# A change to a kernel

A Trainium2 kernel in Tile. Each change is traced through the code before it is run; then its result is given, and at the end why.

## The inputs

From the reference program:

~~~python
D_MODEL = 1024
BATCH = 1
SEQ = 256
DEPTH = 1
HEAD_DIM = 64
SB_HEADS = 6
NSA_HEADS = 6
NSA_KV_GROUPS = 2
NSA_GROUP = NSA_HEADS // NSA_KV_GROUPS
MEM_HEADS = 4
MEM_TOKENS = 256
N_BRANCHES = 3
SB_W = SB_HEADS * HEAD_DIM
NSA_W = NSA_HEADS * HEAD_DIM
NSA_KV_W = NSA_KV_GROUPS * HEAD_DIM
MEM_W = MEM_HEADS * HEAD_DIM
IN_WIDTHS = (SB_W, SB_W, SB_W, NSA_W, 6 * NSA_KV_W, NSA_HEADS * 3, MEM_W, N_BRANCHES * D_MODEL)
IN_DIM = sum(IN_WIDTHS)
SB_Q_BLOCK = 128
NSA_Q_BLOCK = 64
CMP_LEN = 32
CMP_STRIDE = 16
SEL_BLOCK = 64
N_SELECT = 16
WINDOW = 512
FORCED_SCORE = 1e4
PEER_HEADS = 8
PEER_N_KEYS = 128
PEER_N_EXPERTS = PEER_N_KEYS * PEER_N_KEYS
PEER_QUERY_DIM = 256
PEER_TOPK = 16
PEER_T_BLOCK = 32
RMS_EPS = 1e-6
NEG_INF = -1e30
kernel_name = 'hybrid_sb_nsa_mem_peer_block'
_drawn_inputs = setup_inputs
def setup_inputs(seed: int = 0) -> dict:
    key = jax.random.key(seed)
    ks = jax.random.split(key, 24)
    f32 = jnp.float32
    L, D = DEPTH, D_MODEL
    half = PEER_QUERY_DIM // 2
    def nrm(k, shape, scale):
        return jax.random.normal(k, shape, f32) * scale
    return {
        'x': nrm(ks[0], (BATCH, SEQ, D), 1.0),
        'mem': nrm(ks[1], (BATCH, MEM_TOKENS, D), 1.0),
        'mix_norm_g': 1.0 + nrm(ks[2], (L, D), 0.02),
        'mem_norm_g': 1.0 + nrm(ks[3], (L, D), 0.02),
        'w_in': nrm(ks[4], (L, D, IN_DIM), D ** -0.5),
        'b_merge': nrm(ks[5], (L, N_BRANCHES * D), 0.02),
        'cmp_pe_k': nrm(ks[6], (L, CMP_LEN, HEAD_DIM), 0.02),
        'cmp_pe_v': nrm(ks[7], (L, CMP_LEN, HEAD_DIM), 0.02),
        'cmp_w_k': nrm(ks[8], (L, CMP_LEN, HEAD_DIM, HEAD_DIM), (CMP_LEN * HEAD_DIM) ** -0.5),
        'cmp_w_v': nrm(ks[9], (L, CMP_LEN, HEAD_DIM, HEAD_DIM), (CMP_LEN * HEAD_DIM) ** -0.5),
        'w_mem_kv': nrm(ks[10], (L, D, 2 * MEM_W), D ** -0.5),
        'w_sb_br': nrm(ks[11], (L, SB_W, D), SB_W ** -0.5),
        'w_nsa_br': nrm(ks[12], (L, NSA_W, D), NSA_W ** -0.5),
        'w_mem_br': nrm(ks[13], (L, MEM_W, D), MEM_W ** -0.5),
        'w_out': nrm(ks[14], (L, D, D), D ** -0.5),
        'ffn_norm_g': 1.0 + nrm(ks[15], (L, D), 0.02),
        'peer_w_q': nrm(ks[16], (L, D, PEER_HEADS * PEER_QUERY_DIM), D ** -0.5),
        'peer_subkeys': nrm(ks[17], (L, PEER_HEADS, 2, PEER_N_KEYS, half), half ** -0.5),
        'peer_u': nrm(ks[18], (L, PEER_N_EXPERTS, D), D ** -0.5),
        'peer_v': nrm(ks[19], (L, PEER_N_EXPERTS, D), 0.3),
        'final_norm_g': 1.0 + nrm(ks[20], (D,), 0.02),
    }
def setup_inputs(seed=0):
    import zlib
    import numpy as np
    out = dict(_drawn_inputs(seed))
    spreads = {}
    factors = {'mix_norm_g': 3.171,
     'mem_norm_g': 8.0,
     'b_merge': 6.228,
     'cmp_pe_k': 64.0,
     'cmp_pe_v': 38.474,
     'ffn_norm_g': 18.704,
     'final_norm_g': 8.7}
    for name, (base, spread) in spreads.items():
        noise = np.random.default_rng([zlib.crc32(name.encode()), seed]).standard_normal(out[name].shape)
        drawn = base * np.exp(spread * noise) if base else spread * noise
        out[name] = __import__('jax').numpy.asarray(drawn.astype(out[name].dtype))
    for name, factor in factors.items():
        out[name] = (out[name] * factor).astype(out[name].dtype)
    return out
~~~

## The kernel

This version passes the check below. Parts that the changes do not touch are left out, as marked.

~~~python
from contextlib import ExitStack
import numpy as np
import concourse.bass as bass
import concourse.tile as tile
from concourse import mybir
from concourse._compat import with_exitstack
from concourse.masks import make_identity
F32 = mybir.dt.float32
F32R = mybir.dt.float32r
BF = mybir.dt.bfloat16
F16 = mybir.dt.float16
I32 = mybir.dt.int32
U32 = mybir.dt.uint32
AF = mybir.ActivationFunctionType
OP = mybir.AluOpType
AX = mybir.AxisListType
PSUM = bass.MemoryType.PSUM
T = 256
D = 1024
NEG = -1e30
EPS = 1e-6
SLOPES = [float(np.float32(2.0 ** (-8.0 * (h + 1) / 6))) for h in range(6)]
GSCALE = 32768.0
N_W = 82
GH = 64
N_WARM = 12
RAW_BUFS = 3
S_BUFS = 3
@with_exitstack
def hybrid_block(ctx, tc, xt, memt, wst, cmpw, subk, cols, cpe, fng, ut, vt, out):
    nc = tc.nc
    const = ctx.enter_context(tc.tile_pool(name="const", bufs=1))
    big = ctx.enter_context(tc.tile_pool(name="big", bufs=1))
    hb = ExitStack()
    hbp = hb.enter_context(tc.tile_pool(name="hbp", bufs=1, side="right"))
    rawp = ctx.enter_context(tc.tile_pool(name="rawp", bufs=RAW_BUFS))
    sp1 = ctx.enter_context(tc.tile_pool(name="sp1", bufs=S_BUFS))
    sp2 = ctx.enter_context(tc.tile_pool(name="sp2", bufs=S_BUFS))
    psj = ctx.enter_context(tc.tile_pool(name="psj", bufs=2, space=PSUM))
    ctx.enter_context(tc.manual_schedule())
    raws = {}
    nc.scalar.preload_act_table_set("natural_log_exp_and_others")
    def load_raw(r):
        kind, i = raw_list[r]
        t = rawp.tile([128, 2, 1024], F32, name="raw")
        src = {"w": wst, "u": ut, "v": vt}[kind]
        nc.sync.dma_start(t, src[2 * i:2 * i + 2].rearrange("n p c -> p n c"))
        raws[r] = t
    raw_list = [("w", i) for i in range(N_W // 2)]
    job_raw = {}
    for r, (kind, i) in enumerate(raw_list):
        job_raw[kind, i] = r
    u_order = uv_order()
    for kind, i in u_order:
        if i % 2 == 0:
            job_raw[kind, i // 2] = len(raw_list)
            raw_list.append((kind, i // 2))
    pa = ExitStack()
    pA = pa.enter_context(tc.tile_pool(name="pA", bufs=1))
    wk = pa.enter_context(tc.tile_pool(name="wk", bufs=2))
    psa = pa.enter_context(tc.tile_pool(name="psa", bufs=1, space=PSUM))
    xT = pA.tile([128, 8, T], F32, name="xT")
    cc = const.tile([128, 48], F32, name="cc")
    nc.scalar.dma_start(cc, cols)
    next_raw = [0]
    def prefetch(n):
        while next_raw[0] < min(n, len(raw_list)):
            load_raw(next_raw[0])
            next_raw[0] += 1
    nc.sync.dma_start(xT[:, 0:2], xt[:, 0:2])
    raw0 = rawp.tile([128, 2, 1024], F32, name="raw")
    raws[0] = raw0
    nc.sync.dma_start(raw0[:, 0], wst[0])
    nc.sync.dma_start(xT[:, 2:5], xt[:, 2:5])
    nc.sync.dma_start(xT[:, 5:8], xt[:, 5:8])
    nc.sync.dma_start(raw0[:, 1], wst[1])
    next_raw[0] = 1
    prefetch(2)
    mT = big.tile([128, 8, T], F32, name="x2")
    warm = const.tile([128, 512], BF, name="warm")
    nc.vector.memset(warm, 0.0)
    pw = psa.tile([128, 512], F32, name="av")
    for _ in range(N_WARM):
        nc.tensor.matmul(pw, warm[:, 0:128], warm, start=True, stop=True)
    g_mix, g_mem, g_ffn, b_mrg = cc[:, 0:8], cc[:, 8:16], cc[:, 16:24], cc[:, 24:48]
    ident = const.tile([128, 128], F32, name="ident")
    make_identity(nc, ident)
    ones = const.tile([128, 128], F32, name="ones")
    nc.gpsimd.memset(ones, 1.0)
    nhalf = const.tile([128, 2], F32, name="nhalf")
    nc.gpsimd.memset(nhalf, -0.5)
    sqx = pA.tile([128, 8, T], F32, name="nat")
    for k in range(8):
        nc.gpsimd.tensor_tensor(sqx[:, k], xT[:, k], xT[:, k], op=OP.mult)
    nones = pA.tile([128, 128], F32, name="nones")
    nlow = pA.tile([128, 128], F32, name="nlow")
    identb = pA.tile([128, 128], BF, name="identb")
    zb = pA.tile([128, 128], F32, name="zb")
    mskf = pA.tile([128, 128], F32, name="mskf")
    mskb = pA.tile([128, 128], BF, name="mskb")
    dist = pA.tile([128, T], F32, name="dist")
    abias = pA.tile([128, 6, T], F32, name="abias")
    distc = pA.tile([128, 2, 16], F32, name="distc")
    cbias = pA.tile([128, 2, 3, 2, 16], F32, name="cbias")
    rowok = pA.tile([128, 2], F32, name="rowok")
    def late_consts():
        nc.gpsimd.memset(nones, -1.0)
        nc.gpsimd.affine_select(nlow, nones, pattern=[[-1, 128]], compare_op=OP.is_ge, fill=0.0,
                                base=0, channel_multiplier=1)
        nc.vector.tensor_copy(identb, ident)
        nc.gpsimd.memset(zb, 0.0)
        nc.gpsimd.affine_select(mskf, zb, pattern=[[1, 128]], compare_op=OP.is_gt, fill=NEG,
                                base=0, channel_multiplier=-1)
        nc.vector.tensor_copy(mskb, mskf)
        nc.gpsimd.iota(dist, pattern=[[-1, T]], base=128, channel_multiplier=1,
                       allow_small_or_imprecise_dtypes=True)
        nc.gpsimd.iota(distc, pattern=[[128, 2], [-16, 16]], base=-31, channel_multiplier=1,
                       allow_small_or_imprecise_dtypes=True)
        for h in range(6):
            nc.vector.tensor_scalar(abias[:, h], dist, -SLOPES[h], None, op0=OP.mult)
            nc.gpsimd.affine_select(abias[:, h], abias[:, h], pattern=[[-1, T]], compare_op=OP.is_ge,
                                    fill=NEG, base=128, channel_multiplier=1)
        for qt in range(2):
            for a in range(3):
                for g in range(2):
                    nc.vector.tensor_scalar(cbias[:, qt, a, g], distc[:, qt], -SLOPES[a + 3 * g], None,
                                            op0=OP.mult)
            c = cbias[:, qt].rearrange("p a g n -> p (a g) n")
            nc.gpsimd.affine_select(c, c, pattern=[[0, 6], [-16, 16]], compare_op=OP.is_ge, fill=NEG,
                                    base=128 * qt - 31, channel_multiplier=1)
        nc.gpsimd.memset(cbias[:, :, :, :, 15:16], NEG)
        nc.gpsimd.memset(rowok, 1.0)
        nc.gpsimd.affine_select(rowok[:, 0:1], rowok[:, 0:1], pattern=[[0, 1]], compare_op=OP.is_ge,
                                fill=0.0, base=-31, channel_multiplier=1)
    s1, s2 = {}, {}
    n_split = [0]
    def split(key, parts=1):
        kind, i = key
        r = raws[job_raw[kind, i // 2]]
        a = sp1.tile([128, 1024], F32R, name="s1")
        b = sp2.tile([128, 1024], F32R, name="s2")
        src = r[:, i % 2]
        eng = nc.gpsimd if on_pool(key) else nc.vector
        w = 1024 // parts
        for n in range(parts):
            c = slice(n * w, n * w + w)
            nc.scalar.activation(a[:, c], src[:, c], AF.Copy)
            eng.tensor_tensor(b[:, c], src[:, c], a[:, c].bitcast(F32), op=OP.subtract)
        s1[key], s2[key] = a, b
    def hsplit(dst1, dst2, src, g):
        nc.scalar.activation(dst1, src, AF.Copy, scale=g)
        nc.vector.scalar_tensor_tensor(dst2, src, g, dst1.bitcast(F32), op0=OP.mult, op1=OP.subtract)
    def ssq(ps, d, sq):
        for t in range(2):
            nc.tensor.matmul(ps[:, t:t + 1], sq[:, t * 128:t * 128 + 128], ones[:, 0:1],
                             start=(d == 0 and t == 0), stop=True, skip_group_check=True)
    def rms_a(ps, name):
        rs = const.tile([128, 2], F32, name=name + "r")
        nc.vector.tensor_scalar(rs, ps, 1.0 / D, EPS, op0=OP.mult, op1=OP.add)
        nc.gpsimd.tensor_tensor(rs, rs, nhalf, op=OP.pow)
        dg = wk.tile([128, 2, 128], F32, name="diag", tag="w1", bufs=4)
        for t in range(2):
            nc.vector.tensor_scalar(dg[:, t], ident, rs[:, t:t + 1], None, op0=OP.mult)
        return rs, dg
    def rms_b(rs, dg, name):
        rb = wk.tile([128, T], F32, name="rmb", tag="w1", bufs=4) if name == "rm" else \
            big.tile([128, T], F32, name=name + "b")
        p = psa.tile([128, T], F32, name="pt", bufs=2)
        nc.tensor.matmul(p, ones, dg.rearrange("p a b -> p (a b)"), start=True, stop=True)
        nc.vector.tensor_copy(rb, p)
        return rs, rb
    def mm3(dst, l1, l2, r1, r2, first, last):
        nc.tensor.matmul(dst, l1, r1, start=first, stop=False)
        nc.tensor.matmul(dst, l1, r2, start=False, stop=False)
        nc.tensor.matmul(dst, l2, r1, start=False, stop=last)
    order = [("w", i) for i in range(N_W)] + list(u_order)
    pos = {k: n for n, k in enumerate(order)}
    done_split = [0]
    LOOK = 2
    waiting = []
    def defer(k, fn, pre=False):
        waiting.append([k, fn, pre])
    def run_deferred(all_=False, pre=False):
        for w in [w for w in waiting if all_ or w[2] == pre]:
            w[0] -= 1
            if w[0] <= 0 or all_:
                waiting.remove(w)
                w[1]()
    def ahead(key):
        run_deferred(pre=True)
        ahead_split(key)
        run_deferred()
    def ahead_split(key):
        n = pos[key] + LOOK
        while done_split[0] <= min(n, len(order) - 1):
            k = order[done_split[0]]
            r = job_raw[k[0], k[1] // 2]
            prefetch(r + 1)
            split(k)
            done_split[0] += 1
            nxt = done_split[0]
            if nxt < len(order):
                prefetch(job_raw[order[nxt][0], order[nxt][1] // 2] + 1)
        prefetch(min(len(raw_list), job_raw[order[min(n, len(order) - 1)][0], order[min(n, len(order) - 1)][1] // 2] + RAW_BUFS - 1))
    hA1 = big.tile([128, 8, T], F32R, name="hA1")
    hA2 = big.tile([128, 8, T], F32R, name="hA2")
    for k in range(2):
        hsplit(hA1[:, k], hA2[:, k], xT[:, k], g_mix[:, k:k + 1])
    split(order[0], 2)
    done_split[0] = 1
    for k in range(2, 8):
        hsplit(hA1[:, k], hA2[:, k], xT[:, k], g_mix[:, k:k + 1])
    def t_job(i, h1, h2, evac, zb=False):
        key = ("w", i)
        ahead(key)
        a = s1[key].rearrange("p (k c) -> p k c", k=8)
        b = s2[key].rearrange("p (k c) -> p k c", k=8)
        p = psa.tile([128, T], F32, name="z", bufs=3) if zb else psj.tile([128, T], F32, name="pj")
        for k in range(8):
            mm3(p, a[:, k], b[:, k], h1[:, k], h2[:, k], k == 0, k == 7)
        if evac is not None:
            evac(p)
        return p
    def n_jobs(i0, n, kper, width, h1, h2, evac):
        ps = [psj.tile([128, width], F32, name="pj") for _ in range(2)]
        for n_ in range(n):
            key = ("w", i0 + n_)
            ahead(key)
            ks = list(range(n_ * kper, min(8, (n_ + 1) * kper)))
            a = s1[key][:, :kper * width].rearrange("p (k c) -> p k c", k=kper)
            b = s2[key][:, :kper * width].rearrange("p (k c) -> p k c", k=kper)
            for t in range(2):
                for k in ks:
                    kk = k - n_ * kper
                    ts = slice(t * 128, (t + 1) * 128)
                    mm3(ps[t], h1[:, k, ts], h2[:, k, ts], a[:, kk], b[:, kk], k == 0, k == 7)
                if n_ == n - 1:
                    evac(ps[t], t)
            tick()
    steps, ran, now = [], {}, [0]
    def step(name, fn, deps, cost=1):
        steps.append((name, fn, deps, cost))
    def did(name):
        ran[name] = now[0]
    def tick(limit=1):
        now[0] += 1
        n = 0
        for st in list(steps):
            name, fn, deps, cost = st
            if n + cost > limit:
                continue
            if all(d in ran and now[0] - ran[d] >= k for d, k in deps):
                fn()
                ran[name] = now[0]
                steps.remove(st)
                n += cost
    rmsx, rmsm = [], []
    def get_rms():
        return rmsx
    def ev_q(dst):
        def f(p):
            rs, rb = get_rms()
            nc.vector.scalar_tensor_tensor(dst, p, 0.125, rb, op0=OP.mult, op1=OP.mult)
        return f
    def ev_k(dst, which=None):
        def f(p):
            rs, rb = which() if which else get_rms()
            nc.vector.tensor_tensor(dst, p, rb, op=OP.mult)
        return f
    sbq = [pA.tile([128, T], F32, name=f"sbq{i}") for i in range(3)]
    sbk = [pA.tile([128, T], F32, name=f"sbk{i}") for i in range(3)]
    sbv = pA.tile([128, 2, 384], F32, name="sbv")
    nq = [pA.tile([128, T], F32, name=f"nq{i}") for i in range(3)]
    nk = [pA.tile([128, T], F32, name=f"nk{i}") for i in range(2)]
    ck = pA.tile([128, T], F32, name="ck")
    cv = pA.tile([128, T], F32, name="cv")
    nv = pA.tile([128, 2, 256], F32, name="nv")
    gate = pA.tile([128, 2, 3, 3, 2], F32, name="gate")
    mq = [pA.tile([128, T], F32, name=f"mq{i}") for i in range(2)]
    mk = [pA.tile([128, T], F32, name=f"mk{i}") for i in range(2)]
    mv = pA.tile([128, 2, 256], F32, name="mv")
    at1 = pA.tile([128, 8, T], F32R, name="at1")
    at2 = pA.tile([128, 8, T], F32R, name="at2")
    zt, at = {}, {}
    def sb_scores(h):
        pr, hs = h // 2, slice((h % 2) * 64, (h % 2) * 64 + 64)
        z = psa.tile([128, 384], F32, name=("z", "pt")[h % 2], bufs=(3, 2)[h % 2])
        zt[h] = z
        q, k = sbq[pr][hs], sbk[pr][hs]
        nc.tensor.matmul(z[:, 0:256], k[:, 0:128], q, start=True, stop=True)
        nc.tensor.matmul(z[:, 256:384], k[:, 128:256], q[:, 128:256], start=False, stop=True,
                         skip_group_check=True)
        e = wk.tile([128, 384], F32, name="e", tag="w2", bufs=5)
        zt[h, "sp"] = e
        def f1_():
            nc.scalar.activation(e, z, AF.Abs)
            nc.scalar.activation(e, e, AF.Exp, scale=-1.0)
            nc.scalar.activation(e, e, AF.Ln, bias=1.0)
        def f2_():
            nc.vector.scalar_tensor_tensor(e, z, 0.0, e, op0=OP.max, op1=OP.add)
            for c in (0, 256):
                nc.gpsimd.affine_select(e[:, c:c + 128], e[:, c:c + 128], pattern=[[1, 128]],
                                        compare_op=OP.is_gt, fill=0.0, base=0, channel_multiplier=-1)
        defer(1, f1_)
        defer(2, f2_)
    def sb_sums(h):
        z, sp = zt[h], zt[h, "sp"]
        kw = dict(start=False, skip_group_check=True)
        nc.tensor.matmul(z[:, 0:256], nlow, sp[:, 0:256], stop=True, **kw)
        nc.tensor.matmul(z[:, 128:256], nones, sp[:, 256:384], stop=True, **kw)
        nc.tensor.matmul(z[:, 256:384], nlow, sp[:, 256:384], stop=True, **kw)
        nc.tensor.matmul(z[:, 0:128], identb, mskb, stop=True, **kw)
        nc.tensor.matmul(z[:, 256:384], identb, mskb, stop=True, **kw)
        if h % 2 == 0:
            at[h // 2] = wk.tile([128, 2, 384], F32, name="sba", tag="w4", bufs=3)
        a = at[h // 2]
        defer(1, lambda: nc.scalar.activation(a[:, h % 2], z, AF.Exp))
    def out_split(i, p):
        def f():
            for s in range(2):
                r = slice(s * 64, s * 64 + 64)
                nc.scalar.activation(at1[r, i], p[r, s], AF.Copy)
                nc.vector.tensor_tensor(at2[r, i], p[r, s], at1[r, i].bitcast(F32), op=OP.subtract)
        defer(1, f)
    def sb_out(pr):
        p = psa.tile([128, 2, T], F32, name="av")
        cs = slice(pr * 128, pr * 128 + 128)
        a = at[pr]
        nc.tensor.matmul(p, sbv[:, 0, cs], a[:, :, 0:256], start=True, stop=True)
        nc.tensor.matmul(p[:, :, 128:256], sbv[:, 1, cs], a[:, :, 256:384], start=False, stop=True,
                         skip_group_check=True)
        out_split(pr, p)
    cs_ = {}
    def cmp_shift(which):
        src = ck if which == 0 else cv
        if which == 0:
            cs_["kb"] = pA.tile([128, 2, 2, T], F32, name="nat")
# ... lines 338 to 347 left out
    def cmp_shift2(which):
        kb = cs_["kb", which]
        pe = cpet[:, which]
        for rows, g in ((slice(64, 128), 0), (slice(0, 64), 1)):
            v = kb[rows, g, 0:240].rearrange("p (n l) -> p n l", l=16)
            nc.vector.tensor_tensor(v, v, pe[rows, None, :].to_broadcast([64, 15, 16]), op=OP.add)
    def cmp_mm(which):
        kb = cs_["kb", which]
        w = cw[which].rearrange("p (b c) -> p b c", c=128)
        p = psa.tile([128, 2, 15], F32, name="pt", bufs=2)
        for l in range(16):
            nc.tensor.matmul(p, w[:, l], kb[:, :, l:240:16], start=(l == 0), stop=(l == 15))
        if which == 0:
            load_cw(1)
            t = pA.tile([128, 2, 16], F32, name="kct")
# ... lines 363 to 367 left out
        else:
            t = wk.tile([128, 3, 2, 16], F32, name="vct", bufs=1)
# ... lines 370 to 374 left out
    def cmp_vt():
        t = cs_["vct"]
        pv = psa.tile([96, 128], F32, name="pt", bufs=2)
        nc.tensor.transpose(pv, t.rearrange("p a g n -> p (a g n)"), ident)
        vb = pA.tile([96, 3, 128], F32, name="vb")
        nc.gpsimd.memset(vb, 0.0)
        for a in range(3):
            nc.vector.tensor_copy(vb[a * 32:a * 32 + 32, a], pv[a * 32:a * 32 + 32])
        cs_["vb"] = vb
    def cmp_scores():
        p = psa.tile([128, 2, 3, 32], F32, name="pt", bufs=2)
# ... lines 386 to 389 left out
        s = wk.tile([128, 12, 16], F32, name="cs", bufs=1)
        nc.vector.tensor_tensor(s, p.rearrange("p q a (g n) -> p (q a g) n", g=2),
                                cbias.rearrange("p q a g n -> p (q a g) n"), op=OP.add)
        m = wk.tile([128, 3, 12], F32, name="cm", bufs=1)
# ... lines 394 to 397 left out
        def f2_():
            nc.vector.tensor_reduce(m[:, 1], s, axis=AX.X, op=OP.add)
            nc.vector.reciprocal(m[:, 2], m[:, 1])
            for qt in range(2):
                nc.vector.scalar_tensor_tensor(
                    m[:, 2, qt * 6:qt * 6 + 6], gate[:, qt, 0].rearrange("p a g -> p (a g)"),
                    rowok[:, qt:qt + 1], m[:, 2, qt * 6:qt * 6 + 6], op0=OP.mult, op1=OP.mult)
            nc.vector.tensor_tensor(s, s, m[:, 2, :, None].to_broadcast([128, 12, 16]), op=OP.mult)
        defer(2, f2_)
    def cmp_t():
        s = cs_["pc"].rearrange("p (q b) n -> p q (b n)", q=2)
        p = psa.tile([96, 2, 128], F32, name="pt", bufs=2)
        for qt in range(2):
            nc.tensor.transpose(p[:, qt], s[:, qt], ident)
        t = pA.tile([96, T], F32, name="pct")
        defer(1, lambda: nc.scalar.activation(t, p.rearrange("p a b -> p (a b)"), AF.Copy))
        cs_["pct"] = t
    P = {}
    def nsa_s(a, qt):
        n = 128 * (qt + 1)
        pt = wk.tile([128, 2, 2, n], F32, name=f"np{qt}", tag=("w2", "w4")[qt], bufs=(5, 3)[qt])
        P[a, qt] = pt
        st = wk.tile([128, 3, 2, 2], F32, name="nst", bufs=3)
        zs = [psa.tile([128, 2, n], F32, name="z", bufs=3) for _ in range(2)]
# ... lines 422 to 432 left out
        def f():
            for g in range(2):
                for br in range(2):
                    nc.scalar.activation(pt[:, g, br], pt[:, g, br], AF.Exp, bias=st[:, 0, g, br:br + 1],
                                         accum_out=st[:, 1, g, br:br + 1])
        defer(1, f)
        defer(2, lambda: nsa_n(a, qt), True)
    def nsa_n(a, qt):
        st, pt = P[a, qt, "st"], P[a, qt]
        nc.vector.reciprocal(st[:, 2], st[:, 1])
        nc.vector.tensor_tensor(st[:, 2], st[:, 2], gate[:, qt, 1:3, a].rearrange("p b g -> p g b"),
                                op=OP.mult)
        for g in range(2):
            for br in range(2):
                nc.vector.tensor_scalar(pt[:, g, br], pt[:, g, br], st[:, 2, g, br:br + 1], None, op0=OP.mult)
    def nsa_t(a, br):
        p0 = psa.tile([128, 2, 256], F32, name="pt", bufs=2)
# ... lines 450 to 452 left out
        t0 = wk.tile([128, 2, 256], F32, name="pT0", tag="w2", bufs=5)
        defer(1, lambda: nc.scalar.activation(t0, p0, AF.Copy))
        p1 = psa.tile([128, 2, 128], F32, name="z", bufs=3)
        for g in range(2):
            nc.tensor.transpose(p1[:, g], P[a, 1][:, g, br, 128:256], ident)
        t1 = wk.tile([128, 2, 128], F32, name="pT1", tag="w1", bufs=4)
        defer(1, lambda: nc.vector.tensor_copy(t1, p1))
        P["T", a, br] = (t0, t1)
    def nsa_av(a):
        p = psa.tile([128, 2, T], F32, name="av")
        for br in range(2):
            t0, t1 = P["T", a, br]
            c = slice(br * 128, br * 128 + 128)
            nc.tensor.matmul(p, nv[:, 0, c], t0, start=(br == 0), stop=True, skip_group_check=True)
            nc.tensor.matmul(p[:, :, 128:256], nv[:, 1, c], t1, start=False, stop=True, skip_group_check=True)
        for s in range(2):
            nc.tensor.matmul(p[:, s], cs_["vb"][:, a], cs_["pct"], start=False, stop=True, skip_group_check=True)
        out_split(3 + a, p)
    def mem_s(m, qt):
        z = [psa.tile([128, 256], F32, name="z", bufs=3) for _ in range(2)]
# ... lines 473 to 475 left out
        st = wk.tile([128, 3, 2], F32, name="mst", bufs=3)
        pt = wk.tile([128, 2, 256], F32, name="mp", tag="w2", bufs=5)
# ... lines 478 to 481 left out
        def f1_():
            for s in range(2):
                nc.scalar.activation(pt[:, s], z[s], AF.Exp, bias=st[:, 0, s:s + 1],
                                     accum_out=st[:, 1, s:s + 1])
        def f2_():
            nc.vector.reciprocal(st[:, 2], st[:, 1])
            for s in range(2):
                nc.vector.tensor_scalar(pt[:, s], pt[:, s], st[:, 2, s:s + 1], None, op0=OP.mult)
        defer(1, f1_)
        defer(2, f2_)
    def mem_t(m, kt):
        p = psa.tile([128, 2, 256], F32, name="pt", bufs=2)
        for s in range(2):
            for qt in range(2):
                nc.tensor.transpose(p[:, s, qt * 128:qt * 128 + 128],
                                    P["m", m, qt][:, s, kt * 128:kt * 128 + 128], ident)
        t = wk.tile([128, 2, 256], F32, name="pT0", tag="w2", bufs=5)
        defer(1, lambda: nc.scalar.activation(t, p, AF.Copy))
        P["mT", m, kt] = t
    def mem_av(m):
        p = psa.tile([128, 2, T], F32, name="av")
        for kt in range(2):
            nc.tensor.matmul(p, mv[:, kt, m * 128:m * 128 + 128], P["mT", m, kt], start=(kt == 0),
                             stop=(kt == 1))
        out_split(6 + m, p)
    for h in range(6):
        step(f"sbs{h}", lambda h=h: sb_scores(h), [("sb", 1)] + ([(f"sbm{h - 4}", 1)] if h > 3 else []))
        step(f"sbm{h}", lambda h=h: sb_sums(h), [(f"sbs{h}", 3)])
        if h % 2:
            step(f"sbo{h // 2}", lambda h=h: sb_out(h // 2), [(f"sbm{h}", 2), ("sbv", 1)])
    for m in range(2):
        for qt in range(2):
            step(f"ms{m}{qt}", lambda m=m, qt=qt: mem_s(m, qt),
                 [("mem", 1), ("sbm4", 0)] + ([("mt01", 0)] if m else []))
        for kt in range(2):
            step(f"mt{m}{kt}", lambda m=m, kt=kt: mem_t(m, kt), [(f"ms{m}0", 3), (f"ms{m}1", 3), ("sbm5", 0)])
        step(f"mo{m}", lambda m=m: mem_av(m), [(f"mt{m}0", 2), (f"mt{m}1", 2), ("sbo2", 0)])
    for w in range(2):
        step(f"ch{w}", lambda w=w: cmp_shift(w), [("ckv", 1)], 0)
        step(f"ci{w}", lambda w=w: cmp_shift2(w), [(f"ch{w}", 2)], 0)
        step(f"cm{w}", lambda w=w: cmp_mm(w), [(f"ci{w}", 1)] + ([("cm0", 3)] if w else []))
    step("cv", cmp_vt, [("cm1", 1)], 0)
    step("cs", cmp_scores, [("cm0", 1), ("nv", 1)])
    step("ct", cmp_t, [("cs", 3)], 0)
    for a in range(3):
        for qt in (1, 0):
            step(f"ns{a}{qt}", lambda a=a, qt=qt: nsa_s(a, qt),
                 [("nsa", 1), ("mt11", 0)])
        for br in range(2):
            step(f"nt{a}{br}", lambda a=a, br=br: nsa_t(a, br), [(f"ns{a}1", 3), (f"ns{a}0", 3), ("nv", 1)])
        step(f"no{a}", lambda a=a: nsa_av(a), [(f"nt{a}0", 2), (f"nt{a}1", 2), ("ct", 2), ("cv", 1)])
    pz = [t_job(i, hA1, hA2, None, True) for i in range(2)]
    ps = psa.tile([128, 2], F32, name="pt", bufs=2)
    for k in range(8):
        ssq(ps, k, sqx[:, k])
    ra = rms_a(ps, "rx")
    pz.append(t_job(2, hA1, hA2, None, True))
    rmsx.extend(rms_b(*ra, "rx"))
    for i in range(3):
        ev_k(sbk[i])(pz[i])
    nc.sync.dma_start(mT, memt)
    sqm = pA.tile([128, 8, T], F32, name="nat")
    for i in range(3):
        t_job(3 + i, hA1, hA2, ev_q(sbq[i]))
        if i == 0:
            late_consts()
    did("sb")
    def sq_mem(k):
        nc.gpsimd.tensor_tensor(sqm[:, k], mT[:, k], mT[:, k], op=OP.mult)
        if k:
            nc.gpsimd.tensor_tensor(sqm[:, k], sqm[:, k], sqm[:, k - 1], op=OP.add)
    for k in range(8):
        defer(1 + k * 5 // 8, lambda k=k: sq_mem(k))
    cw = {}
    def load_cw(i):
        cw[i] = pA.tile([128, 2048], F32, name="cw")
        nc.gpsimd.dma_start(cw[i], cmpw[i])
    cpet = pA.tile([128, 2, 16], F32, name="cpet")
    nc.gpsimd.dma_start(cpet, cpe)
    load_cw(0)
    def ev_sbv(p, t):
        nc.scalar.activation(sbv[:, t], p, AF.Copy, scale=get_rms()[0][:, t:t + 1])
    n_jobs(6, 4, 2, 384, hA1, hA2, ev_sbv)
    did("sbv")
    hB1 = hbp.tile([128, 8, T], F32R, name="hB1")
    hB2 = hbp.tile([128, 8, T], F32R, name="hB2")
    for i in range(2):
        t_job(10 + i, hA1, hA2, ev_q(mq[i]))
        for k in range(4 * i, 4 * i + 4):
            hsplit(hB1[:, k], hB2[:, k], mT[:, k], g_mem[:, k:k + 1])
        tick()
    ps = psa.tile([128, 2], F32, name="pt", bufs=2)
    ssq(ps, 0, sqm[:, 7])
    ra = rms_a(ps, "rm")
    p0 = t_job(12, hB1, hB2, None)
    tick()
    rmsm.extend(rms_b(*ra, "rm"))
    ev_k(mk[0], lambda: rmsm)(p0)
    t_job(13, hB1, hB2, ev_k(mk[1], lambda: rmsm))
    tick()
    def ev_mv(p, t):
        nc.scalar.activation(mv[:, t], p, AF.Copy, scale=rmsm[0][:, t:t + 1])
    n_jobs(14, 2, 4, 256, hB1, hB2, ev_mv)
    did("mem")
    for i in range(2):
        t_job(16 + i, hA1, hA2, ev_k((ck, cv)[i]))
        tick()
    did("ckv")
    for i in range(3):
        t_job(18 + i, hA1, hA2, ev_q(nq[i]))
        tick()
    for i in range(2):
        t_job(21 + i, hA1, hA2, ev_k(nk[i]))
        tick()
    did("nsa")
    def ev_nv(p, t):
        rs = get_rms()[0]
        nc.scalar.activation(nv[:, t], p[:, 0:256], AF.Copy, scale=rs[:, t:t + 1])
        gt = gate[:, t].rearrange("p b a g -> p (b a g)")
        nc.scalar.activation(gt, p[:, 256:274], AF.Copy, scale=rs[:, t:t + 1])
        nc.scalar.activation(gt, gt, AF.Exp, scale=-1.0)
        nc.scalar.activation(gt, gt, AF.Ln, bias=1.0)
        nc.scalar.activation(gt, gt, AF.Exp, scale=-1.0)
    n_jobs(23, 3, 3, 274, hA1, hA2, ev_nv)
    did("nv")
    def ev_sig(j, b):
        def f(p):
            s = sig[b][:, j]
            nc.vector.tensor_tensor(s, p, get_rms()[1], op=OP.mult)
            def g_():
                nc.scalar.activation(s, s, AF.Exp, scale=-1.0, bias=nbm[:, b * 8 + j:b * 8 + j + 1])
                nc.scalar.activation(s, s, AF.Ln, bias=1.0)
                nc.scalar.activation(s, s, AF.Exp, scale=-1.0)
            defer(1, g_)
        return f
    nbm = const.tile([128, 24], F32, name="nbm")
    nc.vector.tensor_scalar(nbm, b_mrg, -1.0, None, op0=OP.mult)
    sig = {}
    for i in range(24):
        b = (1, 0, 2)[i // 8]
        if i % 8 == 0:
            sig[b] = (pA, big, pA)[b].tile([128, 8, T], F32, name=("nat", "x2", "cw")[b])
        t_job(26 + i, hA1, hA2, ev_sig(i % 8, b))
        tick(1 + (i in (10, 13)))
        if DBGS:
            print("merge", i, [x[0] for x in steps])
    sk = big.tile([128, 16, 128], F32, name="sk")
    nc.sync.dma_start(sk, subk)
    while steps:
        tick(2)
        run_deferred(pre=True)
        run_deferred()
    run_deferred(True)
    m1 = big.tile([128, 8, T], F32R, name="hA1")
    m2 = big.tile([128, 8, T], F32R, name="hA2")
    def m_tail(j, t2, eng):
        nc.scalar.activation(m1[:, j], t2, AF.Copy)
        eng.tensor_tensor(m2[:, j], t2, m1[:, j].bitcast(F32), op=OP.subtract)
    prev = None
    for j in range(8):
        key = ("w", 50 + j)
        ahead(key)
        if prev is not None:
            m_tail(j - 1, prev, nc.gpsimd)
        a = s1[key].rearrange("p (k c) -> p k c", k=8)
        b = s2[key].rearrange("p (k c) -> p k c", k=8)
        p01 = psj.tile([128, 2, T], F32, name="pj")
        p2 = psa.tile([128, T], F32, name="z", bufs=3)
        for dst, ks in ((p01[:, 0], range(0, 3)), (p2, range(6, 8)), (p01[:, 1], range(3, 6))):
            for k in ks:
                mm3(dst, a[:, k], b[:, k], at1[:, k], at2[:, k], k == ks[0], k == ks[-1])
        t01 = wk.tile([128, 2, T], F32, name="t01", tag="w2", bufs=5)
        t2 = wk.tile([128, T], F32, name="t2", tag="w1", bufs=4)
        eng = nc.vector if j == 7 else nc.gpsimd
        nc.vector.tensor_tensor(t01[:, 0], p01[:, 0], sig[0][:, j], op=OP.mult)
        nc.vector.tensor_tensor(t2, p2, sig[2][:, j], op=OP.mult)
        eng.tensor_tensor(t2, t2, t01[:, 0], op=OP.add)
        nc.vector.tensor_tensor(t01[:, 1], p01[:, 1], sig[1][:, j], op=OP.mult)
        eng.tensor_tensor(t2, t2, t01[:, 1], op=OP.add)
        prev = t2
    m_tail(7, prev, nc.vector)
    x2 = big.tile([128, 8, T], F32, name="x2")
    f1 = hbp.tile([128, 8, T], F32R, name="hB1")
    f2 = hbp.tile([128, 8, T], F32R, name="hB2")
    pend, evs = [], []
    for d in range(8):
        def ev(p, d=d):
            nc.vector.tensor_tensor(x2[:, d], p, xT[:, d], op=OP.add)
            if d < 7:
                defer(1, lambda: hsplit(f1[:, d], f2[:, d], x2[:, d], g_ffn[:, d:d + 1]))
            else:
                hsplit(f1[:, d], f2[:, d], x2[:, d], g_ffn[:, d:d + 1])
            sq = wk.tile([128, T], F32, name="sq", tag="w1", bufs=4)
            nc.gpsimd.tensor_tensor(sq, x2[:, d], x2[:, d], op=OP.mult)
            if d:
                nc.gpsimd.tensor_tensor(sq, sq, pend.pop(0), op=OP.add)
            pend.append(sq)
        evs.append(ev)
    for i in range(2):
        key = ("w", 58 + i)
        ahead(key)
        evs[i].p = psa.tile([128, T], F32, name="z", bufs=3)
    for ks in (range(0, 7), range(7, 8)):
        for i in range(2):
            a = s1["w", 58 + i].rearrange("p (k c) -> p k c", k=8)
            b = s2["w", 58 + i].rearrange("p (k c) -> p k c", k=8)
            for k in ks:
                mm3(evs[i].p, a[:, k], b[:, k], m1[:, k], m2[:, k], k == 0, k == 7)
            if 7 in ks:
                evs[i](evs[i].p)
    for d in range(2, 8):
        t_job(58 + d, m1, m2, evs[d])
    h1 = big.tile([128, 8, T], F32R, name="hA1")
    h2 = big.tile([128, 8, T], F32R, name="hA2")
    rmsf = []
    qt_ = {}
    def ev_pq(i):
        def f(p):
            qt_[i] = big.tile([128, T], F32, name=("pq0", "pq1", "rxb")[i]) if i < 3 else \
                sel.tile([128, T], F32, name=f"pq{i % 3}")
            nc.vector.tensor_tensor(qt_[i], p, rmsf[1], op=OP.mult)
        return f
    p0 = t_job(66, f1, f2, None, True)
    pss = psa.tile([128, 2], F32, name="pt", bufs=2)
    ssq(pss, 0, pend.pop(0))
    ra = rms_a(pss, "rf")
    p1 = t_job(67, f1, f2, None, True)
    p2 = t_job(68, f1, f2, None, True)
    rmsf.extend(rms_b(*ra, "rf"))
    ev_pq(0)(p0)
    ev_pq(1)(p1)
    ev_pq(2)(p2)
    if DEBUG:
        nc.sync.dma_start(out[0], x2)
        nc.sync.dma_start(out[1], at1.bitcast(F32))
        nc.sync.dma_start(out[2], at2.bitcast(F32))
        pa.close()
        hb.close()
        return
    def norm_h(d):
        tmp = sel.tile([128, T], F32, name=f"hn{d % 2}")
        nc.vector.scalar_tensor_tensor(tmp, x2[:, d], g_ffn[:, d:d + 1], rmsf[1], op0=OP.mult, op1=OP.mult)
        nc.scalar.activation(h1[:, d], tmp, AF.Copy)
        nc.gpsimd.tensor_tensor(h2[:, d], tmp, h1[:, d].bitcast(F32), op=OP.subtract)
    pa.close()
    ring = ctx.enter_context(tc.tile_pool(name="ring", bufs=1))
    pso = ctx.enter_context(tc.tile_pool(name="pso", bufs=1, space=PSUM))
    psg = ctx.enter_context(tc.tile_pool(name="psg", bufs=2, space=PSUM))
    RA = ring.tile([128, 32, T], F32, name="RA")
    RB = ring.tile([128, 32, T], F32, name="RB")
    io4 = ring.tile([128, 128, 4], F16, name="io4")
    nc.gpsimd.iota(io4, pattern=[[1, 128], [0, 4]], base=0, channel_multiplier=0,
                   allow_small_or_imprecise_dtypes=True)
    se = ExitStack()
    sel = se.enter_context(tc.tile_pool(name="sel", bufs=1, side="right"))
    sc = [sel.tile([128, 16, 128], F32, name=f"sc{t}") for t in range(2)]
    pg = {}
    def scores(i):
        if i % 4 == 0:
            for t in range(2):
                pg[t] = psg.tile([128, 4, 128], F32, name="pg")
        for t in range(2):
            nc.tensor.matmul(pg[t][:, i % 4], qt_[i][:, t * 128:t * 128 + 128], sk[:, i], start=True, stop=True)
        if i % 4 == 3:
            for t in range(2):
                nc.scalar.activation(sc[t][:, i - 3:i + 1], pg[t], AF.Copy)
            for ii in range(i - 3, i + 1):
                for t in range(2):
                    bg2.append((1.4, lambda ii=ii, t=t: top_keys(t, ii)))
    bg2 = []
    debt = [0.0]
    def tick2(budget):
        debt[0] += budget
        while bg2 and bg2[0][0] <= debt[0]:
            c, f = bg2.pop(0)
            debt[0] -= c
            f()
        if not bg2:
            debt[0] = 0.0
    tv = [sel.tile([128, 16, 16], F32, name=f"tv{t}") for t in range(2)]
    ti = [sel.tile([128, 16, 16], U32, name=f"ti{t}") for t in range(2)]
    def top16(vals, idx, src):
        nc.vector.max(vals[:, 0:8], src)
        nc.vector.max_index(idx[:, 0:8], vals[:, 0:8], src)
        nc.vector.match_replace(src, vals[:, 0:8], src, -3.0e38)
        nc.vector.max(vals[:, 8:16], src)
        nc.vector.max_index(idx[:, 8:16], vals[:, 8:16], src)
    def top_keys(t, i):
        top16(tv[t][:, i], ti[t][:, i], sc[t][:, i])
    io16 = sel.tile([128, 16], F16, name="io16")
    nc.gpsimd.iota(io16, pattern=[[1, 16]], base=0, channel_multiplier=0, allow_small_or_imprecise_dtypes=True)
    gt = big.tile([128, 4, T], F16, name="sk")
    sd = {}
    def sel_a(t):
        c = sel.tile([128, 8, 16, 16], F32, name="cand", tag="cand")
        sd["c", t] = c
        a = tv[t].rearrange("p (h s) k -> p h s k", s=2)
        for h in range(8):
            nc.vector.tensor_tensor(c[:, h], a[:, h, 0, :, None].to_broadcast([128, 16, 16]),
                                    a[:, h, 1, None, :].to_broadcast([128, 16, 16]), op=OP.add)
        sd["bv", t] = sel.tile([128, 8, 16], F32, name=f"bv{t}")
        sd["bi", t] = sel.tile([128, 8, 16], U32, name=f"bi{t}")
    def sel_b(t, h):
        top16(sd["bv", t][:, h], sd["bi", t][:, h], sd["c", t][:, h].rearrange("p a b -> p (a b)"))
    def sel_c(t):
        bv, bi = sd["bv", t], sd["bi", t]
        mx = sel.tile([128, 8], F32, name=f"mx{t}")
        nc.vector.tensor_copy(mx, bv[:, :, 0])
        nc.vector.tensor_tensor(bv, bv, mx[:, :, None].to_broadcast([128, 8, 16]), op=OP.subtract)
        sd["mx", t] = mx
    def sel_x():
        for t in range(2):
            nc.scalar.activation(sd["bv", t], sd["bv", t], AF.Exp)
    def sel_c2(t):
        bv, bi, mx = sd["bv", t], sd["bi", t], sd["mx", t]
        nc.vector.tensor_reduce(mx, bv, axis=AX.X, op=OP.add)
        nc.vector.reciprocal(mx, mx)
        nc.vector.tensor_scalar(mx, mx, GSCALE, None, op0=OP.mult)
        nc.vector.tensor_tensor(bv, bv, mx[:, :, None].to_broadcast([128, 8, 16]), op=OP.mult)
        pp = sel.tile([128, 2, 8, 16], U32, name="pp")
        nc.vector.tensor_scalar(pp[:, 0], bi, 4, None, op0=OP.logical_shift_right)
        nc.vector.tensor_scalar(pp[:, 1], bi, 15, None, op0=OP.bitwise_and)
        pf = sel.tile([128, 2, 8, 16], F16, name="pf")
        nc.vector.tensor_copy(pf, pp)
        sd["pf", t] = pf
        tf = sel.tile([128, 16, 16], F16, name="tf")
        nc.vector.tensor_copy(tf, ti[t])
        sd["tf", t] = tf
    def sel_d(t, s, h0):
        if h0 == 0:
            sd["eq"] = sel.tile([128, 8, 16, 16], F16, name="eq", tag="cand")
        eq = sd["eq"]
        pf = sd["pf", t][:, s]
        tf = sd["tf", t].rearrange("p (h s) k -> p h s k", s=2)[:, :, s]
        for h in range(h0, h0 + 2):
            nc.vector.tensor_tensor(eq[:, h], pf[:, h, :, None].to_broadcast([128, 16, 16]),
                                    io16[:, None, :].to_broadcast([128, 16, 16]), op=OP.is_equal)
            nc.vector.tensor_tensor(eq[:, h], eq[:, h], tf[:, h, None, :].to_broadcast([128, 16, 16]),
                                    op=OP.mult)
    def sel_d2(t, s):
        r = sel.tile([128, 8, 16], F32, name=f"r{t}{s}")
        nc.vector.tensor_reduce(r, sd["eq"], axis=AX.X, op=OP.add)
        sd["r", t, s] = r
    def sel_e(t):
        p = psg.tile([128, 3, 128], F32, name="pg")
        for n, src in enumerate((sd["r", t, 0], sd["r", t, 1], sd["bv", t])):
            nc.tensor.transpose(p[:, n], src.rearrange("p h k -> p (h k)"), ident)
        c = slice(t * 128, t * 128 + 128)
        nc.scalar.activation(gt[:, 0:3, c], p, AF.Copy)
        nc.vector.tensor_tensor(gt[:, 3, c], p[:, 2], gt[:, 2, c], op=OP.subtract)
# ... lines 832 to 842 left out
    slots = {}
    def slot(i):
        if 32 <= i < 64:
            return RB[:, i - 32]
        if 64 <= i < 96:
            return slots["RC"][:, i - 64]
        return RA[:, i % 32]
    def u_job(i):
# ... lines 851 to 854 left out
        p = psj.tile([128, T], F32, name="pj")
# ... lines 856 to 859 left out
        else:
            t = gp.tile([128, T], F32, name="ga")
# ... lines 862 to 864 left out
    def v_split(i):
        w1 = gp.tile([128, T], F32R, name="w1", bufs=3)
        w2 = gp.tile([128, T], F32R, name="w2", bufs=3)
        nc.scalar.activation(w1, slot(i), AF.Copy)
        nc.vector.tensor_tensor(w2, slot(i), w1.bitcast(F32), op=OP.subtract)
        ws[i] = (w1, w2)
    po = [[pso.tile([128, 512], F32, name=f"po{t}{c}") for c in range(2)] for t in range(2)]
    def add_x2():
        for t in range(2):
            for d in range(8):
                nc.tensor.matmul(po[t][d // 4][:, d % 4 * 128:d % 4 * 128 + 128], x2[:, d, t * 128:t * 128 + 128],
                                 ident, start=(d % 4 == 0), stop=False, skip_group_check=True)
    def v_job(i, last=False):
        key = ("v", i)
        if i not in ws:
            v_split(i)
        ahead(key)
        if i + 1 not in ws and i + 1 < 128 and i != 63:
            v_split(i + 1)
        for t in range(2):
            v_mm(i, t, last)
    def v_mm(i, t, last=False):
        w1, w2 = ws[i]
        a, b = s1["v", i], s2["v", i]
        tsl = slice(t * 128, t * 128 + 128)
        for l, r in ((w1, a), (w1, b), (w2, a)):
            for c in range(2):
                nc.tensor.matmul(po[t][c], l[:, tsl], r[:, c * 512:c * 512 + 512], start=False,
                                 stop=(last and l is w2), skip_group_check=True)
    def g_prep(half, q):
        if q >= 32:
            return
        oj = gp.tile([128, 2, 128, 4], F16, name="oj")
        oi = gp.tile([128, 2, GH, 4], F16, name="oi")
        gi = gp.tile([128, 2, 2, GH, 4], F16, name="gi")
# ... lines 900 to 908 left out
    def g_mm(half, q):
        oj, gi = gs.pop((half, q))
        p = psg.tile([128, 8, GH], F32, name="pg")
        for k in range(8):
            for s in range(2):
                nc.tensor.matmul(p[:, k], oj[:, k // 4, :, k % 4], gi[:, s, k // 4, :, k % 4],
                                 start=(s == 0), stop=(s == 1))
        gs["p", half, q] = p
    def g_apply(half, q):
# ... lines 918 to 921 left out
        for n in range(2):
            src = pv[:, n * 32:n * 32 + 32]
            if half == 0:
                dst = (RA, RB)[n][:, :, c]
            else:
                dst = (slots["RC"], RA)[n][:, :, c]
            if half == 1 and n == 1:
                nc.vector.tensor_scalar(dst, src, 1.0 / GSCALE, None, op0=OP.mult)
            else:
                nc.vector.scalar_tensor_tensor(dst, src, 1.0 / GSCALE, dst, op0=OP.mult, op1=OP.mult)
    fs = const.tile([128, 2, 4], F32, name="fs")
    def finish(t):
        o = ring.tile([128, D], F32, name=("RA", "RB")[t])
        nc.scalar.activation(o[:, 0:512], po[t][0], AF.Square, accum_out=fs[:, t, 0:1])
        nc.scalar.activation(o[:, 512:1024], po[t][1], AF.Square, accum_out=fs[:, t, 1:2])
        nc.vector.tensor_scalar(fs[:, t, 2:3], fs[:, t, 0:1], 1.0 / D, EPS, op0=OP.mult, op1=OP.add)
        nc.vector.scalar_tensor_tensor(fs[:, t, 2:3], fs[:, t, 1:2], 1.0 / D, fs[:, t, 2:3], op0=OP.mult, op1=OP.add)
        nc.gpsimd.tensor_tensor(fs[:, t, 3:4], fs[:, t, 2:3], nhalf[:, 0:1], op=OP.pow)
        for c in range(2):
            cs = slice(c * 512, c * 512 + 512)
            nc.vector.scalar_tensor_tensor(o[:, cs], po[t][c], fs[:, t, 3:4], fg[:, cs], op0=OP.mult, op1=OP.mult)
            (nc.sync, nc.scalar)[c].dma_start(out[0, t * 128:t * 128 + 128, cs], o[:, cs])
    first = True
    for i in range(64):
        u_job(i)
        if first:
# ... lines 948 to 956 left out
            for t in range(2):
                bg2.append((9.0 if t == 0 else 2.5, lambda t=t: sel_c2(t)))
                for s in range(2):
                    for h in range(0, 8, 2):
# ... lines 961 to 970 left out
    gp = ctx.enter_context(tc.tile_pool(name="gp", bufs=2))
    fg = gp.tile([128, D], F32, name="fg", bufs=1)
    nc.gpsimd.dma_start(fg, bass.AP(tensor=fng.tensor, offset=fng.offset, ap=[[0, 128], [1, D]]))
    rc = ctx.enter_context(tc.tile_pool(name="rc", bufs=1))
    slots["RC"] = rc.tile([128, 32, T], F32, name="RC")
    g_prep(0, 0)
    q = 0
    for i in range(30):
        u_job(64 + i)
        for _ in range(2 if i in (10, 20) else 1):
            g_prep(0, q + 1)
            g_mm(0, q)
# ... lines 983 to 1013 left out
DEBUG = False
DBGS = False
def uv_order():
    o = [("u", i) for i in range(96)] + [("v", i) for i in range(64)]
    for i in range(32):
        o += [("u", 96 + i), ("v", 64 + i)]
    return o + [("v", 96 + i) for i in range(32)]
def on_pool(key):
    kind, i = key
    if kind == "w":
        return i >= 68 and i % 2 == 0
    if kind == "u":
        return (i % 4 != 3 if i < 48 else i % 2 == 0) if i < 64 else i < 96
    if kind == "v":
        return 32 <= i < 96
    return False
def host(inputs):
# ... lines 1031 to 1033 left out
    def tcols(w, cols):
        a = w[:, cols]
        pieces.append(a.reshape(8, 128, 128).transpose(1, 0, 2).reshape(128, 1024))
    def ncols(w, cols, kper):
        a = w[:, cols]
        n = a.shape[1]
        for k0 in range(0, 8, kper):
            b = a[k0 * 128:(k0 + kper) * 128].reshape(-1, 128, n).transpose(1, 0, 2).reshape(128, -1)
            pieces.append(np.concatenate([b, np.zeros((128, 1024 - b.shape[1]), b.dtype)], 1))
# ... lines 1043 to 1071 left out
    for i in range(16):
        tcols(f["peer_w_q"][0], i * 128 + r(128))
    wst = np.stack(pieces)
    assert len(wst) == N_W, len(wst)
    x, mem = f["x"][0], f["mem"][0]
    tr = lambda a: a.T.reshape(8, 128, T).transpose(1, 0, 2)
# ... lines 1078 to 1082 left out
    return {
        "xt": tr(x), "memt": tr(mem), "wst": wst, "cmpw": cw,
        "subk": f["peer_subkeys"][0].reshape(16, 128, 128).transpose(2, 0, 1),
        "cols": np.concatenate([col(f["mix_norm_g"][0]), col(f["mem_norm_g"][0]), col(f["ffn_norm_g"][0]),
# ... lines 1087 to 1091 left out
_INS = ["xt", "memt", "wst", "cmpw", "subk", "cols", "cpe", "fng", "ut", "vt"]
_OUTS = [((1, T, D), "float32")]
def kernel(**inputs):
# ... lines 1095 to 1099 left out
    for name in _INS:
        a = np.ascontiguousarray(laid[name])
        arrays[f"in_{name}_dram"] = a
        args.append(nc.dram_tensor(f"in_{name}_dram", a.shape, mybir.dt.from_np(a.dtype), kind="ExternalInput").ap())
    for i, (shape, dtype) in enumerate(_OUTS):
        args.append(nc.dram_tensor(f"out_{i}_dram", shape, mybir.dt.from_np(np.dtype(dtype)), kind="ExternalOutput").ap())
# ... lines 1106 to 1110 left out
~~~

## The check

Each version is built for the chip and then run in the instruction-level simulator with its race detector on. The run must end, and the outputs must be finite and agree with the reference within bounds. A version can fail by a data race, a semaphore race, a deadlock, NaN or inf, wrong values, a read of memory that it has not written, or a refusal by the build. The simulator fills memory that was never written with NaN and refuses most reads of bytes that still belong to an earlier tile. Tile gives a tile its slot at its first write; tiles of one tag take their slots in the order in which the code first writes them, while other ready work may be reordered; a deadlock over slots is found when the kernel is built.

## Change 1, to the kernel above

~~~diff
--- before.py
+++ after.py
@@ -75,7 +75,11 @@
     nc.sync.dma_start(xT[:, 5:8], xt[:, 5:8])
     nc.sync.dma_start(raw0[:, 1], wst[1])
     next_raw[0] = 1
-    prefetch(2)
+    raw1 = rawp.tile([128, 2, 1024], F32, name="raw")
+    raws[1] = raw1
+    for i in range(2):
+        nc.sync.dma_start(raw1[:, i], wst[2 + i])
+    next_raw[0] = 2
     mT = big.tile([128, 8, T], F32, name="x2")
     warm = const.tile([128, 512], BF, name="warm")
     nc.vector.memset(warm, 0.0)
@@ -196,7 +200,7 @@
             k = order[done_split[0]]
             r = job_raw[k[0], k[1] // 2]
             prefetch(r + 1)
-            split(k)
+            split(k, 2 if k == ("w", 1) else 1)
             done_split[0] += 1
             nxt = done_split[0]
             if nxt < len(order):
@@ -622,7 +626,7 @@
         if i % 8 == 0:
             sig[b] = (pA, big, pA)[b].tile([128, 8, T], F32, name=("nat", "x2", "cw")[b])
         t_job(26 + i, hA1, hA2, ev_sig(i % 8, b))
-        tick(1 + (i in (10, 13)))
+        tick(1 + (i > 16))
         if DBGS:
             print("merge", i, [x[0] for x in steps])
     sk = big.tile([128, 16, 128], F32, name="sk")
@@ -681,7 +685,7 @@
         key = ("w", 58 + i)
         ahead(key)
         evs[i].p = psa.tile([128, T], F32, name="z", bufs=3)
-    for ks in (range(0, 7), range(7, 8)):
+    for ks in (range(0, 6), range(6, 8)):
         for i in range(2):
             a = s1["w", 58 + i].rearrange("p (k c) -> p k c", k=8)
             b = s2["w", 58 + i].rearrange("p (k c) -> p k c", k=8)
~~~

### Trace

1. Hunks in order:
   - Hunk 1 replaces `prefetch(2)` by an explicit `raw1` (tag raw, 3 slots) filled by two sync DMAs, then sets `next_raw[0] = 2`.
   - Hunk 2 splits `("w", 1)` in two column halves (tags s1, s2).
   - Hunk 3 replaces the extra merge tick at i=10 and 13 by one at i=17 to 23. It moves nsa steps (tags w1, w2, w4, nst; PSUM z, pt, av).
   - Hunk 4 regroups k of jobs 58 and 59 as 0..5 then 6..7 (two z tiles, m1, m2).

2. Hunk 1. The old call ran `load_raw(1)`, moving `src[2:4]` into one tile. Now `raw1[:, i]` receives `wst[2 + i]` for i=0,1: same bytes, both halves covered. `raws[1] = raw1` precedes the first `split` of ("w",2), whose `job_raw` is 1. Later prefetches start at raw 2. First-write order is still raw0, raw1, raw2.

3. Hunk 2. `w = 1024 // 2` gives columns 0:512 and 512:1024. Each half is an ACT copy into `a[:, c]`, then a subtract on DVE (`on_pool` is false below w68). All 1024 columns are written before ("w",1) is read. ("w",0) already used this form, with legal operands.

4. Hunk 3 needs the step schedule. Counting ticks: `sb` at 0, sbs0 1, sbs1 2, sbs2 3, sbm0 4, sbm1 5, sbm2 6, sbo0 7, sbs3 8, sbs4 9, sbs5 10, sbm3 11, sbm4 12, sbo1 13 (with ch0, ch1), sbm5 14, ms00 15 (ci0, ci1), sbo2 16, ms01 17, cm0 18, none 19, mt00 20. Merge i=0 is tick 21: mt01 21, ms10 22, mo0 23, ms11 24, cm1 25, cv and cs 26, mt10 27, mt11 28, ns01 and ct 29, mo1 30. All this precedes i=10, so it is unchanged.

5. New order from i=10 (tick 31): ns00 31, ns11 32, ns10 33, nt00 34, nt01 35, nt10 36, no0 37. At i=17 (38): nt11 and ns21. ns20 39, no1 40, none 41, nt20 and nt21 42, none 43, no2 44 at i=23. Every step has run, so `while steps:` does nothing. Is anything left undone? `run_deferred(True)` runs all waiting entries, including the last `out_split` and the last `g_`.

6. Do sig tiles take slots still needed? `sig[0]` takes "nat" at i=8; its earlier holder `kb` is last read by cm1 at i=4. `sig[2]` takes "cw" at i=16; cm1 read that too. Neither moved.

7. Tag w2, 5 slots, first writes: pT(mt10), pT(mt11), np0_0, np0_1, pT00, pT01, pT10, pT11, np0_2, pT20, pT21. pT01 and pT10 replace tiles read by mo1 at 30. pT11 replaces np0_0, last read by nt01 at 35. np0_2 at 39 and pT20 replace pT00 and pT01, read by no0 at 37. pT21 replaces np0_1, last read by nt11 at 38. The t01 tiles follow no2. No first write precedes the old tile's last reader.

8. Tag w4, 3 slots: np1_0, np1_1, np1_2 follow sba0..2, all read by tick 16. Tag w1, 4 slots: pT1 for nt20 replaces that of nt00 (no0, 37). nst, 3 slots: ns10 at 33 replaces ns01's, whose `nsa_n` runs at the ahead of i=10; ns20 replaces ns11's, finished at i=13.

9. PSUM. At tick 38 nt11 takes one z whose copy is deferred, and ns21 two more: three of three slots. nt10's z is emptied at the ahead of i=16. At 39 ns20 wants two; nt11's was emptied at the ahead of i=18. nsa_s's z readers are partly left out, but the old tick 31 issued ns00 and ns11 together, four z tiles over three slots, so those readers are likely not deferred past the step. pt: nt20 and nt21 fill both slots, and nt11's copy ran at i=18. av: 37, 40, 44, each emptied at the following ahead or by the final flush.

10. Is P normalised before transposing? ns20 at 39 (i=18): `f` at the ahead of i=19, `nsa_n` at the pre pass of i=20, nt20 after i=21. The 3-tick dependency holds for each pair.

11. Hunk 4. `k == 0` starts in the first group, `k == 7` stops in the second, and `7 in ks` evacuates once. The two z tiles hold separate banks, so the starts do not clear one another; per-tile k order stays 0..7. `ahead(("w",59))` splits w61 into w58's slot: ACT and then DVE wait for w58's matmuls. These need m1 and m2, whose `m_tail(7, ...)` is issued earlier, and splits issued earlier too, so no cycle forms.

12. The riskiest access is np0_2 reusing pT00's slot at tick 39; no0 at tick 37 closes it. No fault was found, and arithmetic is unchanged. The forecast is that the version passes.

Verdict before the run: it passes the check (chance of passing: 91 in 100).

### Result

The version passed the check.

## Why change 1 passed

A near version deadlocked:

~~~text
DeadlockException: Deadlock detected!
Tile nst_1853 (needed by I-1860, InstCustomDveAnt from kernel.py::433) is waiting for a slot of tag 'nst' (without tag= or offset=, a tile's tag is its name) of pool 'wk' (bufs=3); all of that tag's slots are held by nst_1773, nst_1786, nst_1840.
Tile raw_2126 (needed by I-2127, InstDMACopy from kernel.py::47) is waiting for a slot of tag 'raw' (without tag= or offset=, a tile's tag is its name) of pool 'rawp' (bufs=3); all of that tag's slots are held by raw_1737, raw_1881, raw_2012.
[cut]
~~~

From that version to this one:

~~~diff
--- before.py
+++ after.py
@@ -627,5 +627,5 @@
             sig[b] = (pA, big, pA)[b].tile([128, 8, T], F32, name=("nat", "x2", "cw")[b])
         t_job(26 + i, hA1, hA2, ev_sig(i % 8, b))
-        tick(1 + (i > 9))
+        tick(1 + (i > 16))
         if DBGS:
             print("merge", i, [x[0] for x in steps])
~~~

The place most easily broken is the three-slot tag `nst` (`name="nst", bufs=3`). Each `nsa_s` step takes one tile, which is free only after its `nsa_n`, queued by `defer(2, lambda: nsa_n(a, qt), True)` and issued at the second `ahead` afterwards.

With `tick(1 + (i > 16))` the steps run at i=8 (ns01), 10 (ns00), 11 (ns11), 12 (ns10), 17 (ns21) and 18 (ns20). ns10 takes ns01's slot, finished at the `ahead` of i=10; ns21 and ns20 follow `nsa_n` calls issued at i=12 and i=13.

With `tick(1 + (i > 9))`, i=10 issues ns00 and ns11, and i=11 issues ns10 and ns21. ns21 then wants a fourth tile, while ns00's `nsa_n` is issued only at the `ahead` of i=12, behind it in the order in which the code issues them. The message agrees: nst_1853 waits on nst_1773, nst_1786 and nst_1840. These are likely ns00, ns11 and ns10, with ns21 waiting: the ids step by 13, 54 and 13, as two pairs would. The `raw` wait is likely a consequence. The rule, that a tile waits until an earlier holder of its tag is released when all of that tag's slots are held, is in the message.

On a chip. No chip run of this version is shown, and a pass in the simulator leaves that open.

The trace in hindsight. Right forecast; Step 8 decided it: ns10 takes ns01's `nst` slot after its `nsa_n` at i=10, and ns20 takes ns11's, finished at i=13. Both recount correctly. It left out ns21, which takes ns00's slot, finished at i=12. Step 12 ranked np0_2 as riskiest, though the near version broke on `nst`, the tag that step 8 closed. Step 4's tick list and step 10 recount as written. Step 9 rested on left-out lines of `nsa_s`, inferring early z readers from the old double step; the pass settles that doubt for the build and simulator, as it does the regrouping in step 11.

To carry over. When a change lets one tick issue more steps, count for each tag the tiles first written before the deferred call that ends the oldest one's use, and compare that count with `bufs`.
